# A change to a kernel

A Trainium2 kernel in raw Bass. Each change is traced through the code before it is run; then its result is given, and at the end why.

## The inputs

From the reference program:

~~~python
D_MODEL = 1024
BATCH = 1
SEQ = 512
DEPTH = 1
DEC_BATCH = 8
DEC_SEQ = 8
PAST_LEN = 4096
PAGE_SIZE = 128
N_HEADS = 8
HEAD_DIM = 64
D_ATTN = N_HEADS * HEAD_DIM
D_CONV = 512
CONV_W = 31
N_IDX_HEADS = 8
IDX_DIM = 32
TOPK_MAX = 256
D_FF = 2816
ROPE_THETA = 10000.0
EPS = 1e-6
Q_BLOCK = 128
IDX_W_SCALE = (N_IDX_HEADS * IDX_DIM) ** -0.5
SPLIT_SIZES = [D_CONV, D_CONV, D_ATTN, D_ATTN, D_ATTN, N_IDX_HEADS * IDX_DIM, IDX_DIM, N_IDX_HEADS, D_MODEL, D_MODEL]
P_IN = sum(SPLIT_SIZES)
SPLIT_AT = [int(i) for i in np.cumsum(SPLIT_SIZES)[:-1]]
kernel_name = "macaron_conv_dsa_hybrid_step"
_drawn_inputs = setup_inputs
def setup_inputs(seed: int = 0) -> dict:
    key = jax.random.key(seed)
    ks = jax.random.split(key, 32)
    n_pages = PAST_LEN // PAGE_SIZE
    n_phys = (DEC_BATCH * n_pages * 5) // 4
    def nrm(k, shape, scale):
        return jax.random.normal(k, shape, jnp.float32) * scale
    def gain(k, shape):
        return 1.0 + 0.05 * jax.random.normal(k, shape, jnp.float32)
    perm = jax.random.permutation(ks[6], n_phys)[:DEC_BATCH * n_pages]
    return {
        "x_prompt": nrm(ks[0], (BATCH, SEQ, D_MODEL), 1.0),
        "x_sample": nrm(ks[1], (DEC_BATCH, DEC_SEQ, D_MODEL), 1.0),
        "cache_k": nrm(ks[2], (DEPTH, n_phys, PAGE_SIZE, N_HEADS, HEAD_DIM), 1.0),
        "cache_v": nrm(ks[3], (DEPTH, n_phys, PAGE_SIZE, N_HEADS, HEAD_DIM), 1.0),
        "cache_idx_k": nrm(ks[4], (DEPTH, n_phys, PAGE_SIZE, IDX_DIM), 1.0),
        "state_conv": nrm(ks[5], (DEPTH, DEC_BATCH, CONV_W - 1, D_CONV), 0.5),
        "page_table": perm.reshape(DEC_BATCH, n_pages).astype(jnp.int32),
        "g_ffn1": gain(ks[7], (DEPTH, D_MODEL)),
        "w_ffn1_in": nrm(ks[8], (DEPTH, D_MODEL, 2 * D_FF), D_MODEL ** -0.5),
        "w_ffn1_out": nrm(ks[9], (DEPTH, D_FF, D_MODEL), D_FF ** -0.5),
        "g_mix": gain(ks[10], (DEPTH, D_MODEL)),
        "w_in": nrm(ks[11], (DEPTH, D_MODEL, P_IN), D_MODEL ** -0.5),
        "g_q": gain(ks[12], (DEPTH, HEAD_DIM)),
        "g_k": gain(ks[13], (DEPTH, HEAD_DIM)),
        "w_dw": nrm(ks[14], (DEPTH, CONV_W, D_CONV), CONV_W ** -0.5),
        "b_dw": nrm(ks[15], (DEPTH, D_CONV), 0.02),
        "g_cln": gain(ks[16], (DEPTH, D_CONV)),
        "b_cln": nrm(ks[17], (DEPTH, D_CONV), 0.02),
        "w_cout": nrm(ks[18], (DEPTH, D_CONV, D_MODEL), D_CONV ** -0.5),
        "w_aout": nrm(ks[19], (DEPTH, D_ATTN, D_MODEL), D_ATTN ** -0.5),
        "w_o": nrm(ks[20], (DEPTH, D_MODEL, D_MODEL), D_MODEL ** -0.5),
        "g_ffn2": gain(ks[21], (DEPTH, D_MODEL)),
        "w_ffn2_in": nrm(ks[22], (DEPTH, D_MODEL, 2 * D_FF), D_MODEL ** -0.5),
        "w_ffn2_out": nrm(ks[23], (DEPTH, D_FF, D_MODEL), D_FF ** -0.5),
    }
def setup_inputs(seed=0):
    import zlib
    import numpy as np
    out = dict(_drawn_inputs(seed))
    spreads = {}
    factors = {'g_q': 8.0, 'b_dw': 4.428, 'g_cln': 3.105, 'b_cln': 8.0, 'g_ffn2': 2.868}
    for name, (base, spread) in spreads.items():
        noise = np.random.default_rng([zlib.crc32(name.encode()), seed]).standard_normal(out[name].shape)
        drawn = base * np.exp(spread * noise) if base else spread * noise
        out[name] = __import__('jax').numpy.asarray(drawn.astype(out[name].dtype))
    for name, factor in factors.items():
        out[name] = (out[name] * factor).astype(out[name].dtype)
    return out
~~~

## The kernel

This version passes the check below. Parts that the changes do not touch are left out, as marked.

~~~python
from contextlib import ExitStack
import numpy as np
import concourse.bass as bass
from concourse import mybir
ALU = mybir.AluOpType
ACT = mybir.ActivationFunctionType
AX = mybir.AxisListType
F32 = mybir.dt.float32
F32R = mybir.dt.float32r
BF16 = mybir.dt.bfloat16
I32 = mybir.dt.int32
P = 128
D = 1024
SEQ, NSEQ, NEW = 512, 8, 8
NS = NSEQ * NEW
NT = NS + SEQ
HALF = NT // 2
KD = D // P
# ... lines 19 to 25 left out
DC = 512
# ... lines 27 to 33 left out
RING = 6
KV = 6
# ... lines 36 to 40 left out
COL_A, COL_B = 0, DC
COL_Q, COL_K, COL_V = 2 * DC, 2 * DC + DA, 2 * DC + 2 * DA
COL_I = 2 * DC + 3 * DA
NI = IH * ID + ID + IH
COL_GC = COL_I + NI
COL_GA = COL_GC + D
def block_cols(tb):
    return (0, P) if tb == 0 else (NS + P * (tb - 1), NS + P * tb)
def constants():
# ... lines 50 to 56 left out
    for name, d in (("rope", HD), ("ropei", ID)):
        half = d // 2
# ... lines 59 to 61 left out
    half, seq, qry = p % 32 // 16, 2 * (p // 32) + p % 16 // 8, p % 8
# ... lines 63 to 67 left out
    col = np.arange(32)
# ... lines 69 to 85 left out
def hybrid_step(nc, inp, con, out):
    ctx = ExitStack()
    with ctx:
        base0 = 16512
        used = {}
        def place(off, items):
            res = []
            for name, shape, dt in items:
                size = int(np.prod(shape[1:])) * (2 if dt == BF16 else 4)
                size = (size + 31) // 32 * 32
                assert off + size <= 229344, (name, off, size)
                res.append(nc.alloc_sbuf_tensor_at(name, list(shape), dt, offset=off))
                used[name] = (off, size)
                off += size
            return res, off
        (xT, h_hi, h_lo, w_raw, w_hi, w_lo, rstd, ident, ones, g1c, gmc, g2c, causal, ptile), arena = place(base0, [
            ("xT", (P, KD, NT), F32), ("h_hi", (P, KD, NT), F32R), ("h_lo", (P, KD, NT), F32R),
            ("w_raw", (P, 2, 1024), F32), ("w_hi", (P, 2, 1024), F32R), ("w_lo", (P, 2, 1024), F32R),
            ("rstd", (P, NT), F32), ("ident", (P, P), F32), ("ones", (P, P), F32),
            ("g1c", (P, KD), F32), ("gmc", (P, KD), F32), ("g2c", (P, KD), F32), ("causal", (P, P), F32),
            ("ptile", (P, 2), I32)])
# ... lines 107 to 111 left out
        (a_hi, a_lo, silu_g, prod_t), _ = place(arena, [
            ("a_hi", (P, KF, NT), F32R), ("a_lo", (P, KF, NT), F32R), ("silu_g", (P, 2, NT), F32), ("prod_t", (P, 2, NT), F32)])
        (sq, hf, xnat), _ = place(arena, [("sq", (P, KD, NT), F32), ("hf", (P, 3, NT), F32), ("xnat", (P, TB, D), F32)])
        (vns, vnp, qTp, kTp, qTs, kTs, iT, wisc, S, attT, idxT), m1 = place(arena, [
            ("vns", (NS, DA), F32), ("vnp", (P, 4, DA), F32), ("qTp", (P, KA, SEQ), F32), ("kTp", (P, KA, SEQ), F32),
            ("qTs", (P, KA, NS), F32), ("kTs", (P, KA, NS), F32), ("iT", (P, 3, NT), F32),
            ("wisc", (P, TB, IH), F32), ("S", (P, WIDTH), F32), ("attT", (P, KA, NT), F32), ("idxT", (P, 2, NS), I32)])
        (ring,), _ = place(used["vnp"][0], [("ring", (P, RING, 1024), F32)])
        (a1h, silu1, prod1), e_ = place(used["vnp"][0], [("a1h", (P, 8, SEQ), F32R), ("silu1", (P, 2, SEQ), F32), ("prod1", (P, 2, SEQ), F32)])
        assert e_ <= used["qTs"][0]
        (a1l,), _ = place(m1, [("a1l", (P, 8, SEQ), F32R)])
        (xs, hTs, tmps), e_ = place(used["S"][0], [("xs", (NS, D), F32), ("hTs", (P, KD, NS), F32), ("tmps", (NS, 512), F32)])
        assert e_ <= used["attT"][0]
        (xnp,), _ = place(used["h_hi"][0], [("xnp", (P, 4, D), F32)])
        (sqp,), _ = place(used["h_lo"][0], [("sqp", (P, KD, SEQ), F32)])
        (hfp,), _ = place(used["w_hi"][0], [("hfp", (P, 3, SEQ), F32)])
        (sq1,), e_ = place(used["vnp"][0], [("sq1", (P, KD, SEQ), F32)])
        assert e_ <= used["qTs"][0]
        (idxs, iros, qks, rt1s, rt2s), _ = place(m1, [
            ("idxs", (NS, 1, NI), F32), ("iros", (NS, 1, 12, ID), F32), ("qks", (NS, 2, DA), F32),
            ("rt1s", (NS, 2, H, 32), F32), ("rt2s", (NS, 2, H, 32), F32)])
        (U_p, yacc), _ = place(m1, [("U_p", (P, KC, CW - 1 + SEQ), F32), ("yacc", (P, KC, NT), F32)])
        (rp,), e_ = place(used["yacc"][0], [("rp", (P, 4, SEQ), F32)])
        (idxn,), _ = place(used["yacc"][0], [("idxn", (P, 4, NI), F32)])
        m2 = m1 + 4 * 2 * NT * 4
        assert e_ <= m2
# ... lines 138 to 149 stand in the diff
        (rt1, rt2), _ = place(used["qTp"][0], [("rt1", (P, 4, H, 32), F32), ("rt2", (P, 4, H, 32), F32)])
        (qrep,), _ = place(used["S"][0], [("qrep", (NS, IH, 4, ID), F32)])
        (ikT, qbd, wst, relud), _ = place(m2, [
            ("ikT", (P, 2, 32, P), F32), ("qbd", (P, NSEQ, 2, P), F32), ("wst", (P, NSEQ, 2, 2, 32), F32), ("relud", (P, 4, 512), F32)])
        (a_s, aTs), _ = place(used["qbd"][0], [("a_s", (NS, FF), F32), ("aTs", (P, KF, NS), F32)])
        (hns,), _ = place(used["a_s"][0], [("hns", (NS, D), F32)])
        (EQ, CUM, SEL), _ = place(m2, [("EQ", (P, WIDTH), F32), ("CUM", (P, WIDTH), F32), ("SEL", (P, WIDTH), F32)])
# ... lines 157 to 159 left out
        (RTi,), _ = place(used["S"][0], [("RTi", (P, 16, P), I32)])
        (adig, bdig, ohA, ohB), _ = place(m2, [
            ("adig", (P, 16, P), BF16), ("bdig", (P, 16, P), BF16), ("ohA", (P, 2, NPAGE, 16, 8), BF16), ("ohB", (P, 2, NPAGE, 16, 8), BF16)])
        (tmpi,), _ = place(used["ohA"][0], [("tmpi", (P, 16, P), I32)])
        (X, lblo, pgp), _ = place(used["ohB"][0] + used["ohB"][1], [("X", (P, NSEQ, P), F32), ("lblo", (P, 8, P), F32), ("pgp", (P, 64, 16), F32)])
        (bd,), _ = place(m2, [("bd", (P, P, 16), F32)])
        (dptb,), _ = place(used["ohA"][0] + used["tmpi"][1], [("dptb", (P, P, 16), F32)])
        (ptb, ptf, dpt, cend, prl, pgs), e_ = place(lookups, [
            ("ptb", (P, NSEQ * NPAGE), I32), ("ptf", (P, NSEQ * NPAGE), F32), ("dpt", (P, NSEQ * NPAGE), F32),
            ("cend", (P, 16), F32), ("prl", (P, 2, P), F32), ("pgs", (P, 2, NS), F32)])
        assert e_ <= used["attT"][0] + used["attT"][1]
        (kv, G, qb, kprod, sgb, U_s, nlog), _ = place(m2, [
            ("kv", (P, KV, 2, DA), F32), ("G", (P, 16, NS), F32), ("qb", (P, 4, DA), F32), ("kprod", (P, 2, DA), F32),
            ("sgb", (P, 2, NT), F32), ("U_s", (P, KC, NSEQ, CW - 1 + NEW), F32), ("nlog", (NS, H, NS), F32)])
        (L, zq), e_ = place(used["qb"][0], [("L", (NS, H, TOPK_S + NS), F32), ("zq", (P, 4, 2, 56), F32)])
        assert e_ <= used["sgb"][0]
        (pT, pnT, mz), e_ = place(used["L"][0], [("pT", (P, 2, H, NS), F32), ("pnT", (NS, H, NS), F32), ("mz", (P, 2, DA), F32)])
        assert e_ <= used["zq"][0]
        (conv_mean, ysq), _ = place(used["sgb"][0], [("conv_mean", (P, NT), F32), ("ysq", (P, KC, NT), F32)])
        (stn, unat), e_ = place(used["attT"][0], [("stn", (120, 2, DC), F32), ("unat", (P, 2, DC), F32)])
        assert e_ <= used["attT"][0] + used["attT"][1]
        (bias_new, m8, headmask, qsel), e_ = place(used["S"][0], [
            ("bias_new", (P, 3, SEQ), F32), ("m8", (P, 8), F32), ("headmask", (P, DA), F32), ("qsel", (P, 16), F32)])
        assert e_ <= used["attT"][0]
        (ropetp, ropeip, iro), e_ = place(used["attT"][0], [
            ("ropetp", (P, TB, HD), F32), ("ropeip", (P, TB, ID), F32), ("iro", (P, 4, 12, ID), F32)])
        assert e_ <= used["attT"][0] + used["attT"][1]
        (pTp, gpack), e_ = place(used["iT"][0], [("pTp", (P, 2, 4, P), F32), ("gpack", (P, KC, NS), F32)])
        assert e_ <= used["wisc"][0]
        (Lp, Pp, mzb), e_ = place(used["h_lo"][0], [("Lp", (P, 2, SEQ), F32), ("Pp", (P, 4, SEQ), F32), ("mzb", (P, 2, DA), F32)])
# ... lines 190 to 199 left out
        def S_(name):
            if name not in sems:
                sems[name] = ctx.enter_context(nc.semaphore(name))
            return sems[name]
# ... lines 204 to 214 stand in the diff
        ROOT = {"sample 1": 1, "prompt 1": 2, "sample 2": 3, "qk sample": 4, "prompt 2": 5, "q": 6, "k": 7, "conv": 8, "all 3": 9}
# ... lines 216 to 218 left out
            return U1 + 4 * i + 8 * (i // 4)
# ... lines 220 to 226 stand in the diff
            return 16 * (n // 16) + 4 * (n % 4) + n % 16 // 4
        KEYS = [v for v, c in ((57, 1), (58, 2), (60, 2), (61, 1), (62, 2), (63, 1), (64, 2), (65, 1), (66, 2), (67, 3)) for n in range(c)]
        KEYS += [UA + n for n in range(4)] + [UA + 4 + n * 2 // 5 for n in range(10)] + [UA + 9 + n // 2 for n in range(6)]
        KEYS += [UA + 12 + n * 2 // 5 for n in range(10)]
# ... lines 231 to 233 left out
        def gather_after(n):
            if n < KV:
                return 0
            if n < NS:
                return KEYS[n - KV] + 2
            if n < NS + KV:
                return max(KEYS[n - KV] + 2, KEYS[NS - 1])
            return None
# ... lines 242 to 245 left out
        win_v = inp["w_in"].rearrange("o (k p) n -> p (o k) n", p=P)
        @block.sync
        def _(sp):
# ... lines 249 to 256 left out
            def load(u, src, slot, n):
                sp.wait_ge(S_("lo_ready"), u + 1)
                sp.sem_inc(S_("turns"), 1)
                dst = w_raw[:, slot, 0:n]
                sp.dma_start(dst.rearrange("p (k n) -> p k n", k=src.shape[1]), src).then_inc(S_(f"raw{slot}"), 16)
            def ffn(u0, w1, w2):
                v1 = w1.rearrange("o (k p) n -> p (o k) n", p=P)
                v2 = w2.rearrange("o (k p) n -> p (o k) n", p=P)
                with sp.Fori(0, FF // 256) as i:
                    for j in range(4):
                        load(u0 + 4 * i + j, v1[:, 4 * (j % 2):4 * (j % 2) + 4, bass.ds(i * 256 + (j // 2) * FF, 256)], j % 2, 1024)
                with sp.Fori(0, 2) as i:
                    for j in range(12):
                        k0 = 4 * (j % 6)
                        k1 = min(k0 + 4, KF)
                        load(u0 + 44 + 12 * i + j, v2[:, k0:k1, bass.ds(i * 512 + (j // 6) * 256, 256)], j % 2, (k1 - k0) * 256)
# ... lines 273 to 293 left out
            sent = [0]
            def queries(u):
                while sent[0] < NS and (u >= in_unit(9) + 4 if sent[0] < 4 else KEYS[sent[0] - 4] + 3 <= u):
                    if sent[0] == 0:
                        sp.wait_ge(S_("nat_stored"), 1)
                        sp.wait_ge(S_("idxT_ready"), 1)
                    query_load(sent[0])
                    sent[0] += 1
            for t, (i0, i1) in enumerate(THIRDS):
                for i in range(i0, i1):
                    for j in range(4):
                        c = i * 256 + (j // 2) * FF
                        load(in_unit(i) + j, f1[:, 4 * (j % 2):4 * (j % 2) + 4, c:c + 256], j % 2, 1024)
                        queries(in_unit(i) + j)
                for cg in range(4):
                    for q in range(2):
                        k0 = 8 * t + 4 * q
# ... lines 311 to 355 stand in the diff
            with sp.Fori(0, 3) as i:
                load(2 * i + (UM + 2), vc[:, :, bass.ds(i * 256 + 256, 256)], 0, 1024)
                load(2 * i + (UM + 3), va[:, :, bass.ds(i * 256 + 256, 256)], 1, 1024)
# ... lines 359 to 369 left out
        def _(pe):
# ... lines 371 to 375 left out
            def unit(u, slot, x_hi, x_lo, kc0, nk, half, first, last, between=None):
                pe.wait_ge(S_("lo_ready"), u + 3)
                hi = w_hi[:, slot, 0:nk * 256].rearrange("p (k n) -> p k n", k=nk)
                lo = w_lo[:, slot, 0:nk * 256].rearrange("p (k n) -> p k n", k=nk)
                for m in range(2):
                    if m and between:
                        between()
                    for k in range(nk):
                        for w, x, fst in ((hi, x_hi, True), (hi, x_lo, False), (lo, x_hi, False)):
                            for hf_ in range(2):
                                mm = pe.matmul(ps[:, 4 * half + 2 * m + hf_, 0:HALF], w[:, k, m * P:(m + 1) * P],
                                               x[:, kc0 + k, hf_ * HALF:(hf_ + 1) * HALF],
                                               start=(first and k == 0 and fst), stop=(last and k == nk - 1 and w is lo))
                mm.then_inc(S_("unit_used"), 1)
# ... lines 390 to 402 left out
            def stream_mm(bank, nk, n, x, k0, first, last):
                i = n_ring[0]
                pe.wait_ge(S_(f"ring{i % RING}"), 16 * (i // RING + 1))
                wt = ring[:, i % RING, 0:nk * n].rearrange("p (k n) -> p k n", k=nk)
# ... lines 407 to 411 left out
            def prompt_unit(u, x_hi, x_lo, c0, kc0, nk, half, first, last):
                pe.wait_ge(S_("lo_ready"), u + 3)
                hi = w_hi[:, u % 2, 0:nk * 256].rearrange("p (k n) -> p k n", k=nk)
                lo = w_lo[:, u % 2, 0:nk * 256].rearrange("p (k n) -> p k n", k=nk)
# ... lines 416 to 421 left out
            def ffn(f, u0, ping0, pong0, hbase):
                pe.wait_ge(S_("h_ready"), hbase + 4)
                with pe.Fori(0, FF // 256) as i:
                    pe.wait_ge(S_("ping_free"), i + (ping0 + 1))
                    for j in range(4):
                        if j == 1:
                            pe.wait_ge(S_("h_ready"), hbase + KD)
                        if j == 2:
                            pe.wait_ge(S_("pong_free"), i + (pong0 + 1))
                        unit(4 * i + (u0 + j), j % 2, h_hi, h_lo, 4 * (j % 2), 4, j // 2, j % 2 == 0, j % 2 == 1)
                pe.wait_ge(S_("act_ready"), KF * (f + 1))
                with pe.Fori(0, 2) as i:
                    for j in range(12):
                        if j == 0:
                            pe.wait_ge(S_("ping_free"), i + (ping0 + 12))
                        if j == 6:
                            pe.wait_ge(S_("pong_free"), i + (pong0 + 12))
                        k0 = 4 * (j % 6)
                        unit(12 * i + (u0 + 44 + j), j % 2, a_hi, a_lo, k0, min(4, KF - k0), j // 6, j % 6 == 0, j % 6 == 5)
# ... lines 441 to 655 left out
            for g, n in enumerate((NI, DA, DA, DA)):
                for j in range(4):
# ... lines 658 to 662 left out
                    pe.wait_ge(S_(f"ring{i % RING}"), 16 * (i // RING + 1))
                    wt = wn[:, SLOT[(4 * g + j) % 6], 0:2 * n].rearrange("p (k n) -> p k n", k=2)
                    for b in range(4):
                        s = 4 * g + b
                        if j == 0 and s >= 8:
# ... lines 668 to 674 stand in the diff
                    if g == 2:
# ... lines 676 to 680 left out
            def mix_unit(n):
# ... lines 682 to 685 left out
                if n == 6:
# ... lines 687 to 693 stand in the diff
                    pe.wait_ge(S_("mz_ready"), g - 1)
                for c in range(2):
                    for a in (a0, a0 + 1):
                        n = NS + 2 * b + a - a0
                        if c == 0:
                            pe.wait_ge(S_(f"kv_in{n % KV}"), 32 * (n // KV + 1))
# ... lines 700 to 732 left out
            def qk_turn():
                pe.wait_ge(S_("qk_ready"), 3)
                for f in range(8):
                    if f >= 2:
                        pe.wait_ge(S_("qkT_evac"), f + 1)
# ... lines 738 to 744 stand in the diff
                    logits_turn()
# ... lines 746 to 821 left out
            with pe.Fori(0, 2) as i:
                for half in range(2):
                    pe.wait_ge(S_("o_free"), 2 * i + (half + 1))
                    unit(4 * i + (UO + 2 * half), 0, m_hi, m_lo, 0, 4, half, True, False)
                    unit(4 * i + (UO + 2 * half + 1), 1, m_hi, m_lo, 4, 4, half, False, True)
            norm_sums(2)
            ffn(1, U2, C_FFN - 1, C_FFN - 1, 2 * KD + 1)
            pe.wait_ge(S_("pong_free"), C_FFN + 13)
            for tb in range(TB):
                n = NS if tb == 0 else P
                c0 = 0 if tb == 0 else NS + P * (tb - 1)
# ... lines 833 to 840 left out
        def _(act):
# ... lines 842 to 860 left out
            def ffn(u0, ping0, f):
                with act.Fori(0, FF // 256) as i:
                    h0 = u0 // 2
                    split_hi(4 * i + (u0 + 1), 1, k=2 * i + h0)
                    split_hi(4 * i + (u0 + 2), 0, k=2 * i + (h0 + 1))
                    act.wait_ge(S_("unit_used"), 4 * i + (u0 + 4))
                    act.wait_ge(S_("prod_taken"), 2 * i + (22 * f + 1))
                    for m in range(2):
                        ins = act.activation(halves(silu_g[:, m, :]), pair_ps(0, m), ACT.Silu)
                        ins.then_inc(S_("silu_ready" if m == 0 else "ping_free"), 1)
                    split_hi(4 * i + (u0 + 3), 1, k=2 * i + (h0 + 1))
                    split_hi(4 * i + (u0 + 4), 0, k=2 * i + (h0 + 2))
                for i in range(2):
                    h0 = u0 // 2 + 22
                    for j in range(1, 13):
                        if i == 0 or j < 12:
                            split_hi(12 * i + (u0 + 44 + j), j % 2, n=512 if j % 6 == 5 else 1024, k=6 * i + (h0 + j // 2))
# ... lines 878 to 881 left out
            def hi(u):
                split_hi(u, u % 2, n=usize(u), k=u // 2)
# ... lines 884 to 900 left out
            def prompt_norm(n, h_f):
                act.wait_ge(S_("ms_ready"), ROOT[f"prompt {n + 1}"])
                act.activation(rstd[:, NS:NT], rstd[:, NS:NT], ACT.Sqrt).then_inc(S_("root_ready"), 1)
                for k in range(KD):
                    act.wait_ge(S_("hf_ready"), KD * n + k + 1)
                    act.activation(h_hi[:, k, NS:NT], h_f(k), ACT.Copy).then_inc(S_("hhi_ready"), 1)
# ... lines 907 to 932 left out
# ... lines 933 to 939 stand in the diff
            act.wait_ge(S_("iT_done"), 1)
            act.activation(iT[:, :, 0:NS], ps[:, 4, 0:3 * NS].rearrange("p (j n) -> p j n", j=3), ACT.Copy).then_inc(S_("iT_evac"), 1)
            act.wait_ge(S_("ms_ready"), ROOT["qk sample"])
            act.activation(small[0:NS, 8:24], small[0:NS, 8:24], ACT.Sqrt).then_inc(S_("root_ready"), 1)
            act.wait_ge(S_("iT_evac"), 1)
            for j in range(2):
                act.activation(iTp[:, j, :].rearrange("p (a h b) -> p a h b", a=4, h=2),
                               iT[:, j, 0:NS].rearrange("p (a b) -> p a b", a=4).unsqueeze(2).to_broadcast([P, 4, 2, 16]), ACT.Copy).then_inc(S_("iTp_ready"), 1)
# ... lines 948 to 960 left out
            for t, (i0, i1) in enumerate(THIRDS):
# ... lines 962 to 973 left out
                for n in range(1, 9 if t < 2 else 8):
                    hi(out_unit(t, 0) + n)
            act.wait_ge(S_("ping_free"), 17)
# ... lines 977 to 983 stand in the diff
                    act.activation(iT[:, :, NS + P * b:NS + P * (b + 1)], ps[:, 4 + b, 0:3 * P].rearrange("p (j n) -> p j n", j=3), ACT.Copy)\
                        .then_inc(S_("iT_evac"), 1)
            def relu(first, last):
                for t in range(first, last):
# ... lines 988 to 990 left out
# ... lines 991 to 1010 stand in the diff
                    act.activation(dst[:, b, :], ps[:, (4 * g + b) % 8, 0:n], ACT.Copy).then_inc(S_("nat_evac"), 1)
            def sigmoid(half):
                for m in range(2):
                    act.activation(halves(sgb[:, m, :]), pair_ps(half, m), ACT.Sigmoid).then_inc(S_("sgb_ready" if m == 0 else "mix_free"), 1)
            def fill(b):
# ... lines 1016 to 1019 left out
# ... lines 1020 to 1035 stand in the diff
            qk_root(0)
# ... lines 1037 to 1050 stand in the diff
                act.wait_ge(S_("mix_free"), i + 3)
                act.dma_start(gate_dram[i:i + 1, :, :].rearrange("o p n -> p (o n)"), sgb[:, :, :].rearrange("p m n -> p (m n)"))\
                    .then_inc(S_("gate_saved"), 16)
                if i == 2:
                    act.wait_ge(S_("logitsT_done"), 2)
                    act.activation(pT[:, :, :, :], ps[:, 5:7, :].rearrange("p c (h q) -> p c h q", h=H), ACT.Copy).then_inc(S_("probsT_evac"), 1)
                    act.activation(pnT[:, :, :], ps[0:NS, 7, :].rearrange("p (h q) -> p h q", h=H), ACT.Copy).then_inc(S_("probsT_evac"), 1)
# ... lines 1058 to 1061 left out
                if i == 4:
                    for f in range(8):
                        w, b = f // 4, f % 4
                        act.wait_ge(S_("qkT_done"), f + 2)
                        act.activation((kTp if w else qTp)[:, :, P * b:P * (b + 1)], ps[:, 6 + f % 2, :].rearrange("p (j n) -> p j n", j=4), ACT.Copy)\
                            .then_inc(S_("qkT_evac"), 1)
# ... lines 1068 to 1073 stand in the diff
                    act.activation(U_s[:, j, 4 * b:4 * b + 4, 0:CW - 1], ps[:, b, j * 120:(j + 1) * 120].rearrange("p (s t) -> p s t", s=4),
                                   ACT.Copy).then_inc(S_("us_state"), 1)
            act.wait_ge(S_("unat_done"), 1)
            act.activation(unat[:, 0, :], ps[:, 2, :], ACT.Copy).then_inc(S_("unat_evac"), 1)
            act.activation(unat[0:NS, 1, :], ps[0:NS, 3, :], ACT.Copy).then_inc(S_("unat_evac"), 1)
# ... lines 1079 to 1116 left out
            for k in range(KC):
                act.wait_ge(S_("xc_ready"), k + 1)
                act.activation(ysq[:, k, :], yacc[:, k, :], ACT.Square).then_inc(S_("ln_in"), 1)
            act.wait_ge(S_("ms_ready"), ROOT["conv"])
            act.activation(rstd[:, :], rstd[:, :], ACT.Sqrt).then_inc(S_("root_ready"), 1)
            for k in range(KC):
# ... lines 1123 to 1129 stand in the diff
            act.wait_ge(S_("o_free"), 2 + 4)
# ... lines 1131 to 1134 left out
        def _(dve):
# ... lines 1136 to 1145 left out
            def split_lo(u, slot, n=1024):
                dve.wait_ge(S_("hi_ready"), u + 1)
                dve.tensor_tensor(w_lo[:, slot, 0:n], w_raw[:, slot, 0:n], w_hi[:, slot, 0:n].bitcast(F32), ALU.subtract)\
                    .then_inc(S_("lo_ready"), 1)
            def norm(n, gain):
                dve.wait_ge(S_("sums_ready"), 5)
                dve.tensor_scalar(halves(rstd[:, :]), ps[:, 0:2, 0:HALF], 1.0 / D, EPS, ALU.mult, ALU.add).then_inc(S_("ms_ready"), 1)
                dve.wait_ge(S_("root_ready"), ROOT["all 3"])
                lk(dve.reciprocal(rstd[:, :], rstd[:, :]))
                def low(k):
                    dve.wait_ge(S_("hhi_ready"), KD * n + (n > 0) + k + 1)
                    dve.tensor_tensor(h_lo[:, k, :], hf[:, k % 3, :], h_hi[:, k, :].bitcast(F32), ALU.subtract).then_inc(S_("h_ready"), 1)
                for k in range(KD):
                    if k >= 3:
                        dve.wait_ge(S_("h_ready"), KD * n + (n > 0) + k - 2)
                    dve.scalar_tensor_tensor(out=hf[:, k % 3, :], in0=xT[:, k, :], scalar=gain[:, k:k + 1], in1=rstd[:, :], op0=ALU.mult, op1=ALU.mult)\
                        .then_inc(S_("hf_ready"), 1)
                    if k:
                        low(k - 1)
                low(KD - 1)
                dve.wait_ge(S_("h_ready"), KD * (n + 1) + (n > 0))
            def ffn(u0, f):
                with dve.Fori(0, FF // 256) as i:
                    for j in range(1, 5):
                        split_lo(4 * i + (u0 + j), j % 2)
                    dve.wait_ge(S_("unit_used"), 4 * i + (u0 + 6))
                    dve.wait_ge(S_("ping_free"), i + (C_FFN + 1))
# ... lines 1173 to 1225 left out
            def prompt_norm(n, gain, bank, h_f):
                dve.wait_ge(S_("sums_ready"), n + 1)
                dve.tensor_scalar(rstd[:, NS:NT], ps[:, bank, :], 1.0 / D, EPS, ALU.mult, ALU.add).then_inc(S_("ms_ready"), 1)
                dve.wait_ge(S_("root_ready"), ROOT[f"prompt {n + 1}"])
                lk(dve.reciprocal(rstd[:, NS:NT], rstd[:, NS:NT]))
                def low(k):
                    dve.wait_ge(S_("hhi_ready"), KD * n + (n > 0) + k + 1)
                    dve.tensor_tensor(h_lo[:, k, NS:NT], h_f[:, k % 3, :], h_hi[:, k, NS:NT].bitcast(F32), ALU.subtract).then_inc(S_("h_ready"), 1)
                for k in range(KD):
                    if k >= 3:
                        dve.wait_ge(S_("h_ready"), KD * n + (n > 0) + k - 2)
                    dve.scalar_tensor_tensor(out=h_f[:, k % 3, :], in0=xT[:, k, NS:NT], scalar=gain[:, k:k + 1], in1=rstd[:, NS:NT], op0=ALU.mult, op1=ALU.mult)\
                        .then_inc(S_("hf_ready"), 1)
                    if k:
                        low(k - 1)
                low(KD - 1)
                dve.wait_ge(S_("h_ready"), KD * (n + 1) + (n > 0))
# ... lines 1243 to 1285 left out
            dve.wait_ge(S_("ring_used"), n0 + 4)
# ... lines 1287 to 1289 left out
            dve.wait_ge(S_("iro_ready"), 1)
# ... lines 1291 to 1298 stand in the diff
                lk(fold(qks[:, g, :] if g < 2 else vns[:, :], 1 + g, DA))
            msq = small[0:NS, 8:24]
            qk_squares(qks[:, :, :].rearrange("p b (h d) -> p (b h) d", d=HD), rt1s[:, :, :, :].rearrange("p b h d -> p (b h) d"), msq, small[0:NS, 24:40])\
                .then_inc(S_("ms_ready"), 1)
# ... lines 1303 to 1366 left out
            def u_part(pr, m):
# ... lines 1368 to 1372 left out
                link(dve.tensor_tensor(U_p[:, ch, CW - 1:CW - 1 + HALF - NS], sg[:, 0, NS:HALF], a[:, 0, NS:HALF], ALU.mult))
                dve.tensor_tensor(U_p[:, ch, CW - 1 + HALF - NS:CW - 1 + SEQ], sg[:, 1, :], a[:, 1, :], ALU.mult).then_inc(S_("u_ready"), 1)
# ... lines 1375 to 1381 stand in the diff
# ... lines 1382 to 1552 left out
            dve.tensor_scalar(rstd[:, NS:NT], ps[:, 0, :], 1.0 / D, EPS, ALU.mult, ALU.add).then_inc(S_("ms_ready"), 1)
# ... lines 1554 to 1566 stand in the diff
            dve.tensor_copy(iro[:, :, 9:12, :], iro[:, :, 8:9, :].to_broadcast([P, 4, 3, ID])).then_inc(S_("iro_ready"), 1)
# ... lines 1568 to 1600 left out
            def prompt_qk(w):
                src, g = ((qn, gqb), (kn, gkb))[w]
                dve.wait_ge(S_("nat_evac"), 4 * (w + 2))
                v = src[:, :, :].rearrange("p b (h d) -> p (b h) d", d=HD)
                qk_squares(v, rt1[:, :, :, :].rearrange("p b h d -> p (b h) d"), msq, rt2[:, 0, 0:1, :].rearrange("p a b -> p (a b)"))\
                    .then_inc(S_("ms_ready"), 1)
                dve.wait_ge(S_("root_ready"), ROOT["qk"[w]])
# ... lines 1608 to 1610 left out
                v4 = src[:, :, :].rearrange("p b (h two d) -> p b h two d", two=2, d=32)
                cs = [ropetp[:, 1:TB, c:c + 32].unsqueeze(2).to_broadcast([P, 4, H, 32]) for c in (0, 32)]
# ... lines 1613 to 1619 stand in the diff
            u_pair(1)
# ... lines 1621 to 1626 left out
            dve.tensor_tensor(L[:, :, :], L[:, :, :], mx.unsqueeze(2).to_broadcast([NS, H, TOPK_S + NS]), ALU.subtract).then_inc(S_("shift_ready"), 1)
# ... lines 1628 to 1744 left out
        def _(pool):
# ... lines 1746 to 1779 left out
            def lo(u):
                split_lo(u, u % 2, usize(u))
# ... lines 1782 to 1796 left out
            sent = [0]
            def gather():
                n = sent[0]
                if n >= KV:
                    if n - KV < NS:
                        pool.wait_ge(S_("kv_used"), n - KV + 1)
                    else:
                        pool.wait_ge(S_("pv_used"), n - KV - NS + 1)
                t = n if n < NS else value_token(n - NS)
                for c in range(2):
                    pool.indirect_dma_start(kv[:, n % KV, c, :], None, rows[n // NS], bass.IndirectOffsetOnAxis(ap=idxT[:, c, t:t + 1], axis=0))\
                        .then_inc(S_(f"kv_in{n % KV}"), 16)
                sent[0] += 1
# ... lines 1810 to 1812 left out
            for n in range(KV):
                gather()
            pool.dma_start(ropetp[:, :, :], con["rope"]).then_inc(S_("rope_in"), 16)
# ... lines 1816 to 1836 stand in the diff
            pool.wait_ge(S_("pturn_done"), 32)
            pool.wait_ge(S_("att_group"), 4)
            for k in range(KC):
                pool.wait_ge(S_("swish_ready"), k + 1)
# ... lines 1841 to 1847 stand in the diff
                split_lo(u, u % 2, 1024)
# ... lines 1849 to 1858 left out
def kernel(**inputs):
# ... lines 1860 to 1863 left out
    for name in _IN:
# ... lines 1865 to 1868 left out
        inp[name] = nc.dram_tensor(name, a.shape, mybir.dt.from_np(a.dtype), kind="ExternalInput").ap()
# ... lines 1870 to 1877 left out
~~~

## The check

Each version is built for the chip and then run in the instruction-level simulator with its race detector on. The run must end, and the outputs must be finite and agree with the reference within bounds. A version can fail by a data race, a semaphore race, a deadlock, NaN or inf, wrong values, a read of memory that it has not written, or a refusal by the build. The simulator fills memory that was never written with NaN and refuses most reads of bytes that still belong to an earlier tile.

## Change 1, to the kernel above

~~~diff
--- before.py
+++ after.py
@@ -138,12 +138,7 @@
         (kn,), _ = place(used["yacc"][0], [("kn", (P, 4, DA), F32)])
         (gate_c,), _ = place(used["h_hi"][0], [("gate_c", (P, 4, 2, NT), F32)])
         (wn,), _ = place(used["w_raw"][0], [("wn", (P, 6, 1024), F32)])
-        (h32a,), e_ = place(used["U_p"][0], [("h32a", (P, 4, SEQ), F32)])
-        assert e_ <= used["yacc"][0]
-        (h32b,), e_ = place(used["vnp"][0], [("h32b", (P, 4, SEQ), F32)])
-        assert e_ <= used["qTp"][0]
-        def h32(k):
-            return (h32a if k < 4 else h32b)[:, k % 4, :]
+        (h32,), _ = place(used["h_lo"][0], [("h32", (P, KD, NT), F32)])
         (c_hi, c_lo), _ = place(used["h_lo"][0], [("c_hi", (P, KC, NT), F32R), ("c_lo", (P, KC, NT), F32R)])
         (ikn,), _ = place(m1, [("ikn", (P, PAGE * ID), F32)])
         (qn,), _ = place(used["kTp"][0], [("qn", (P, 4, DA), F32)])
@@ -204,11 +199,10 @@
         block = ctx.enter_context(nc.Block())
         U_FFN = KD // 4 * 2 * (FF // 256) + 4 * 6
         U1, UA = 0, U_FFN
-        UB = UA
-        NATIVE, N_RING = 16, 82
+        NATIVE, N_RING = 40, 82
         SLOT = (4, 1, 3, 5, 0, 2)
-        UG = UB + 8
-        UM = UG + 16
+        NB, NG = 16, 24
+        UM = UA
         UO = UM + 8
         U2 = UO + 8
         C_FFN = 11 + 6
@@ -220,7 +214,7 @@
         def out_unit(t, cg):
             return U1 + 4 * THIRDS[t][1] + 8 * t + 2 * cg
         def usize(u):
-            if u == UA - 1 or (UA > u >= out_unit(2, 0) and u % 2):
+            if (UA > u >= out_unit(2, 0) and u % 2):
                 return 512
             return 1024
         def value_token(n):
@@ -311,45 +305,39 @@
                         k1 = min(k0 + 4, KF)
                         load(out_unit(t, cg) + q, f2[:, k0:k1, cg * 256:cg * 256 + 256], q, (k1 - k0) * 256)
                         queries(out_unit(t, cg) + q)
+            def native_load(m, src, n):
+                if m >= 6:
+                    sp.wait_ge(S_("ring_used"), N_RING + m - 5)
+                elif m in (1, 4):
+                    sp.wait_ge(S_("lo_ready"), UA + (2 if m == 1 else 1))
+                else:
+                    sp.wait_ge(S_("unit_used"), UA + (1 if m in (0, 5) else 2))
+                sp.dma_start(wn[:, SLOT[m % 6], 0:n].rearrange("p (k n) -> p k n", k=src.shape[1]), src).then_inc(S_(f"ring{(N_RING + m) % RING}"), 16)
+                queries(UA + m)
             for g, (col, n) in enumerate(((COL_I, NI), (COL_Q, DA), (COL_K, DA), (COL_V, DA))):
                 for j in range(4):
-                    m = 4 * g + j
-                    if m >= 6:
-                        sp.wait_ge(S_("ring_used"), N_RING + m - 5)
-                    elif m in (1, 4):
-                        sp.wait_ge(S_("lo_ready"), UA + (2 if m == 1 else 1))
-                    else:
-                        sp.wait_ge(S_("unit_used"), UA + (1 if m in (0, 5) else 2))
-                    sp.dma_start(wn[:, SLOT[m % 6], 0:2 * n].rearrange("p (k n) -> p k n", k=2), win_v[:, 2 * j:2 * j + 2, col:col + n])\
-                        .then_inc(S_(f"ring{(N_RING + m) % RING}"), 16)
-                    queries(UA + m)
-            u = UB
-            for pr in range(2):
-                for col in (COL_B, COL_A):
-                    for j in range(2):
-                        if u < UB + 2:
-                            sp.wait_ge(S_("ring_used"), N_RING + (11 if u == UB else 14))
-                        load(u, win_v[:, 4 * j:4 * j + 4, col + 256 * pr:col + 256 * pr + 256], u % 2, 1024)
-                        queries(u + NATIVE)
-                        u += 1
-            def gate_load(n):
-                col, i, j = (COL_GC, COL_GA)[n // 8], n % 8 // 2, n % 2
-                load(UG + n, win_v[:, 4 * j:4 * j + 4, col + 256 * i:col + 256 * i + 256], j, 1024)
-                queries(UG + n + NATIVE)
-            for n in range(16):
-                gate_load(n)
-                if n == 8:
+                    native_load(4 * g + j, win_v[:, 2 * j:2 * j + 2, col:col + n], 2 * n)
+            for m in range(NB, NATIVE):
+                n = m - NG
+                if n < 0:
+                    col = ((COL_B, COL_A)[m % 4 // 2]) + 256 * ((m - NB) // 4)
+                else:
+                    col = (COL_GC, COL_GA)[n // 8] + 256 * (n % 8 // 2)
+                native_load(m, win_v[:, 4 * (m % 2):4 * (m % 2) + 4, col:col + 256], 1024)
+                if n == 10:
                     sp.wait_ge(S_("qk_ready"), 3)
                     for b in range(4):
                         for key, src in (("k_", kn[:, b, :]), ("v_", vnp[:, b, :]), ("ik_", iro[:, b, 8, :])):
                             sp.dma_start(out[key + "prompt"][P * b:P * (b + 1)], src).then_inc(S_("kv_out"), 16)
-                if n == 11:
+                if n == 13:
                     sp.wait_ge(S_("kv_out"), 16 * 12)
                     for b in range(2):
                         sp.dma_start(stn[:, b, :], inp["state_conv"][0, 4 * b:4 * b + 4].rearrange("s t c -> (s t) c")).then_inc(S_("state_in"), 16)
             vc = inp["w_cout"].rearrange("o (k p) n -> p (o k) n", p=P)
             va = inp["w_aout"].rearrange("o (k p) n -> p (o k) n", p=P)
+            sp.wait_ge(S_("ring_used"), N_RING + 35)
             load(UM, vc[:, :, 0:256], 0, 1024)
+            sp.wait_ge(S_("ring_used"), N_RING + 38)
             load(UM + 1, va[:, :, 0:256], 1, 1024)
             sp.wait_ge(S_("gate_saved"), 16 * 9)
             sp.dma_start(gate_c[:, :, :, :].rearrange("p i m n -> p i (m n)"), gate_dram.rearrange("(g i) p n -> g p i n", g=2)[0]).then_inc(S_("gate_c_in"), 16)
@@ -668,7 +656,7 @@
                             pe.wait_ge(S_("nat_evac"), s - 7)
                         for k in range(2):
                             kk = 2 * j + k
-                            mm = pe.matmul(ps[:, s % 8, 0:n], h32(kk)[:, P * b:P * b + P], wt[:, k, :], start=(kk == 0), stop=(kk == KD - 1))
+                            mm = pe.matmul(ps[:, s % 8, 0:n], h32[:, kk, NS + P * b:NS + P * b + P], wt[:, k, :], start=(kk == 0), stop=(kk == KD - 1))
                         if j == 3 and b < 3:
                             mm.then_inc(S_("nat_done"), 1)
                     mm.then_inc(S_("ring_used"), 1)
@@ -687,7 +675,17 @@
                     pe.wait_ge(S_("u_ready"), 2)
                 if n >= 8 and n % 2 == 0:
                     pe.wait_ge(S_("mix_free"), n // 2 - 2)
-                unit(UB + n, n % 2, h_hi, h_lo, 4 * (n % 2), 4, 1 if n in (2, 3, 6, 7) else 0, n % 2 == 0, n % 2 == 1)
+                i = N_RING + NB + n
+                half = 1 if n in (2, 3, 6, 7) else 0
+                pe.wait_ge(S_(f"ring{i % RING}"), 16 * (i // RING + 1))
+                wt = wn[:, SLOT[(NB + n) % 6], :].rearrange("p (k n) -> p k n", k=4)
+                for m in range(2):
+                    for k in range(4):
+                        for hf_ in range(2):
+                            mm = pe.matmul(ps[:, 4 * half + 2 * m + hf_, 0:HALF], wt[:, k, m * P:(m + 1) * P],
+                                           h32[:, 4 * (n % 2) + k, hf_ * HALF:(hf_ + 1) * HALF],
+                                           start=(n % 2 == 0 and k == 0), stop=(n % 2 == 1 and k == 3))
+                mm.then_inc(S_("ring_used"), 1)
             def values(b):
                 g, r, a0 = b // 8, b % 8 // 2, 2 * (b % 2)
                 if b % 8 < 2 and g >= 2:
@@ -738,7 +736,6 @@
                     for j in range(KA):
                         mm = pe.transpose(ps[:, 6 + f % 2, j * P:(j + 1) * P], (qn, kn)[f // 4][:, f % 4, j * P:(j + 1) * P], ident[:, :])
                     mm.then_inc(S_("qkT_done"), 1)
-            pe.wait_ge(S_("h_ready"), 2 * KD + 1)
             for n in range(24):
                 mix_unit(n)
                 if n == 9:
@@ -933,7 +930,7 @@
             act.wait_ge(S_("hsT_done"), 2)
             act.activation(xT[:, :, 0:NS], ps[:, 6, :].rearrange("p (k n) -> p k n", k=KD), ACT.Copy).then_inc(S_("x1T_evac"), 1)
             act.wait_ge(S_("hTs_ready"), 2)
-            act.activation(h_hi[:, :, 0:NS], hTs[:, :, :], ACT.Copy).then_inc(S_("hhi_ready"), 1)
+            act.activation(h32[:, :, 0:NS], hTs[:, :, :], ACT.Copy).then_inc(S_("hhi_ready"), 1)
             act.wait_ge(S_("h_ready"), KD)
             hi(0)
             hi(1)
@@ -977,7 +974,8 @@
             act.wait_ge(S_("pong_free"), 17)
             for k in range(KD):
                 act.activation(sq1[:, k, :], xT[:, k, NS:NT], ACT.Square).then_inc(S_("sq_ready"), 1)
-            prompt_norm(1, h32)
+            act.wait_ge(S_("ms_ready"), ROOT["prompt 2"])
+            act.activation(rstd[:, NS:NT], rstd[:, NS:NT], ACT.Sqrt).then_inc(S_("root_ready"), 1)
             def evac_i():
                 for b in range(4):
                     act.wait_ge(S_("iT_done"), b + 3)
@@ -991,20 +989,14 @@
                     if t >= 4:
                         act.wait_ge(S_("pscore_used"), t - 3)
                     act.activation(rp[:, t % 4, 0:nk], ps[:, 4 + t % 4, 0:nk], ACT.Relu).then_inc(S_("prelu_ready"), 1)
-            def first_hi(u):
-                act.wait_ge(S_("ring_used"), N_RING + (12 if u == UB else 15))
-                hi(u)
             for g, (dst, n) in enumerate(((idxn, NI), (qn, DA), (kn, DA), (vnp, DA))):
                 if g == 2:
                     evac_i()
                     for j in range(3):
                         relu(8 * j, 8 * j + 8)
                     act.wait_ge(S_("pscore_used"), 24)
-                if g == 3:
-                    first_hi(UB)
-                    act.wait_ge(S_("h_ready"), 2 * KD + 1)
                 for b in range(4):
-                    if b < 3 and g < 3:
+                    if b < 3:
                         act.wait_ge(S_("nat_done"), 3 * g + b + 1)
                     else:
                         act.wait_ge(S_("ring_used"), N_RING + 4 * g + 4)
@@ -1020,16 +1012,10 @@
                 act.activation(zq[:, 2 * (b % 2):2 * (b % 2) + 2, :, 24:32], pT[:, :, :, t:t + 5:4].rearrange("p c h a -> p a c h"), ACT.Copy)\
                     .then_inc(S_("zq_ready"), 1)
             for pr in range(2):
-                for j in range(1, 5):
-                    if pr == 0 and j == 1:
-                        first_hi(UB + 1)
-                    else:
-                        hi(UB + 4 * pr + j)
-                    if j == 2:
-                        act.wait_ge(S_("unit_used"), UB + 4 * pr + 4)
-                        if pr == 1:
-                            act.wait_ge(S_("u_ready"), 2)
-                        sigmoid(0)
+                act.wait_ge(S_("ring_used"), N_RING + NB + 4 * pr + 2)
+                if pr == 1:
+                    act.wait_ge(S_("u_ready"), 2)
+                sigmoid(0)
             def qk_root(w):
                 act.wait_ge(S_("ms_ready"), ROOT["qk"[w]])
                 act.activation(small[:, 8:8 + 4 * H], small[:, 8:8 + 4 * H], ACT.Sqrt).then_inc(S_("root_ready"), 1)
@@ -1037,14 +1023,12 @@
             act.wait_ge(S_("u_ready"), 4)
             act.activation(gpack[:, :, :].rearrange("p k (s t) -> p k s t", s=NSEQ), U_s[:, :, :, CW - 1:CW - 1 + NEW], ACT.Copy).then_inc(S_("us_state"), 1)
             for i in range(8):
-                hi(2 * i + UG + 1)
-                hi(2 * i + UG + 2)
                 if i == 1:
                     act.wait_ge(S_("shift_ready"), 1)
                     act.activation(L[:, :, :], L[:, :, :], ACT.Exp, scale=HD ** -0.5).then_inc(S_("exp_ready"), 1)
                 if i == 2:
                     qk_root(1)
-                act.wait_ge(S_("unit_used"), 2 * i + (UG + 4))
+                act.wait_ge(S_("ring_used"), N_RING + NG + 2 * i + 2)
                 act.wait_ge(S_("gate_saved"), 16 * i + 16)
                 sigmoid(0)
                 act.wait_ge(S_("sgb_ready"), i + 3)
@@ -1068,6 +1052,10 @@
                 if i >= 3:
                     fill(2 * i - 4)
                     fill(2 * i - 3)
+            act.wait_ge(S_("ring_used"), N_RING + 39)
+            hi(UM)
+            act.wait_ge(S_("ring_used"), N_RING + NATIVE)
+            hi(UM + 1)
             for b in range(2):
                 act.wait_ge(S_("st_done"), b + 1)
                 for j in range(KC):
@@ -1123,7 +1111,7 @@
                 act.wait_ge(S_("xc_ready"), KC + k + 1)
                 act.activation(yacc[:, k, :], yacc[:, k, :], ACT.Silu, bias=bcln[:, k:k + 1]).then_inc(S_("swish_ready"), 1)
             h0 = UM // 2
-            for j in range(1, 9):
+            for j in range(2, 9):
                 split_hi(UM + j, j % 2, k=h0 + j // 2)
             for j in range(1, 9):
                 split_hi(UO + j, j % 2, k=(UO + j) // 2)
@@ -1291,8 +1279,6 @@
             settle()
             dve.wait_ge(S_("x1T_evac"), 1)
             dve.tensor_copy(qrep[:, :, :, :], iros[:, 0, 0:8, :].unsqueeze(2).to_broadcast([NS, IH, 4, ID])).then_inc(S_("qrep_ready"), 1)
-            dve.wait_ge(S_("hhi_ready"), KD + 1)
-            dve.tensor_tensor(h_lo[:, :, 0:NS], hTs[:, :, :], h_hi[:, :, 0:NS].bitcast(F32), ALU.subtract).then_inc(S_("h_ready"), 1)
             dve.wait_ge(S_("qrep_ready"), 1)
             for g in range(3):
                 dve.wait_ge(S_("ring_used"), n0 + 8 + 4 * g)
@@ -1375,7 +1361,7 @@
             def u_pair(pr):
                 dve.wait_ge(S_("sgb_ready"), pr + 1)
                 dve.wait_ge(S_("mix_free"), pr + 1)
-                dve.wait_ge(S_("unit_used"), UB + 4 * pr + 6)
+                dve.wait_ge(S_("ring_used"), N_RING + NB + 4 * pr + 4)
                 for m in range(2):
                     u_part(pr, m)
                 dve.wait_ge(S_("u_ready"), 2 * pr + 2)
@@ -1554,13 +1540,10 @@
             dve.wait_ge(S_("root_ready"), ROOT["prompt 2"])
             lk(dve.reciprocal(rstd[:, NS:NT], rstd[:, NS:NT]))
             for k in range(KD):
-                dve.scalar_tensor_tensor(out=h32(k), in0=xT[:, k, NS:NT], scalar=gmc[:, k:k + 1], in1=rstd[:, NS:NT], op0=ALU.mult, op1=ALU.mult)\
+                dve.scalar_tensor_tensor(out=h32[:, k, NS:NT], in0=xT[:, k, NS:NT], scalar=gmc[:, k:k + 1], in1=rstd[:, NS:NT], op0=ALU.mult, op1=ALU.mult)\
                     .then_inc(S_("hf_ready"), 1)
             dve.wait_ge(S_("hf_ready"), 2 * KD)
             keys(UA, UA + 4)
-            for k in range(KD):
-                dve.wait_ge(S_("hhi_ready"), KD + 1 + k + 1)
-                dve.tensor_tensor(h_lo[:, k, NS:NT], h32(k), h_hi[:, k, NS:NT].bitcast(F32), ALU.subtract).then_inc(S_("h_ready"), 1)
             dve.wait_ge(S_("rope_in"), 64)
             dve.wait_ge(S_("nat_evac"), 4)
             index_rope(idxn[:, :, :], iro, rt1[:, :, :, :], rt2[:, :, :, :], ropeip, P, 1, 4)
@@ -1613,7 +1596,7 @@
                 rope(v4[:, :, :, 0, :], v4[:, :, :, 1, :], v4[:, :, :, 0, :], v4[:, :, :, 1, :], cs[0], cs[1], rt1[:, :, :, :], rt2[:, :, :, :])
                 dve.sem_inc(S_("qk_ready"), 1)
             keys(UA + 12, UM + NATIVE)
-            dve.wait_ge(S_("ring_used"), N_RING + NATIVE)
+            dve.wait_ge(S_("ring_used"), N_RING + NB)
             link(dve.memset(U_p[:, :, 0:CW - 1], 0.0))
             u_pair(0)
             prompt_qk(0)
@@ -1816,21 +1799,10 @@
             pool.dma_start(ropeip[:, :, :], con["ropei"]).then_inc(S_("rope_in"), 16)
             pool.dma_start(headmask[:, :], con["headmask"]).then_inc(S_("hm_in"), 16)
             pool.dma_start(qsel[:, :], con["qsel"]).then_inc(S_("hm_in"), 16)
-            while sent[0] < 48:
+            while sent[0] < NS + KV:
                 gather()
-            pool.wait_ge(S_("lo_ready"), UB + 2)
-            for u in range(UB, UM + 1):
-                if u < UB + 2:
-                    pool.wait_ge(S_("ring_used"), N_RING + (13 if u == UB else 16))
-                lo(u)
-                while sent[0] < NS + KV and gather_after(sent[0]) <= u + NATIVE:
-                    gather()
-                if u == UG + 1:
-                    pool.wait_ge(S_("logits_ready"), NS + 1)
-                    pool.memset(zq[:, :, :, :], 0.0).then_inc(S_("zq_zero"), 1)
-                if u >= UG + 8:
-                    while sent[0] < min(NS + KV + 2 * (u - UG - 7), 2 * NS):
-                        gather()
+            pool.wait_ge(S_("logits_ready"), NS + 1)
+            pool.memset(zq[:, :, :, :], 0.0).then_inc(S_("zq_zero"), 1)
             while sent[0] < 2 * NS:
                 gather()
             gates = gate_dram.rearrange("(g i) p n -> g p i n", g=2)
@@ -1841,7 +1813,9 @@
                 pool.tensor_copy(c_hi[:, k, :], yacc[:, k, :]).then_inc(S_("chi_ready"), 1)
                 pool.wait_ge(S_("chi_ready"), k + 1)
                 pool.tensor_tensor(c_lo[:, k, :], yacc[:, k, :], c_hi[:, k, :].bitcast(F32), ALU.subtract).then_inc(S_("c_ready"), 1)
-            for u in range(UM + 1, UO + 1):
+            pool.wait_ge(S_("lo_ready"), UM + 2)
+            pool.wait_ge(S_("ring_used"), N_RING + NATIVE)
+            for u in range(UM, UO + 1):
                 if u == UM + 1:
                     pool.wait_ge(S_("t_ready"), KA)
                     pool.dma_start(gate_a[:, :, :, :].rearrange("p i m n -> p i (m n)"), gates[1]).then_inc(S_("gate_in"), 16)
~~~

### Trace

1. The hunks, in order.
- a. `h32` becomes one (P, KD, NT) F32 tensor over `h_lo`; `h32a`, `h32b` go.
- b. NATIVE 16→40, NB=16, NG=24, UM=UA; UB, UG go; UO, U2 drop by 24.
- c. `usize` loses `u == UA - 1`.
- d. SP: `native_load` for m=0..39 into `wn` slots; stores at n==10, state at n==13; two `ring_used` waits before loads UM, UM+1.
- e. PE native matmuls read `h32[:, kk, NS+...]`.
- f. PE `mix_unit`: plain matmuls from `wn` and `h32`, incrementing `ring_used`.
- g. PE loses `h_ready >= 2*KD+1`.
- h. ACT writes `h32[:, :, 0:NS]` instead of `h_hi`.
- i. ACT: `prompt_norm(1)` reduced to the Sqrt.
- j. ACT: `first_hi` and an `h_ready` wait go; `nat_done` wait also for g=3.
- k. ACT sigmoids wait on `ring_used`; `hi(UM)`, `hi(UM+1)` added; later `split_hi` from j=2.
- l. DVE: nine `h_lo` subtractions go; `u_pair` and the memset wait on `ring_used`; `h32` written at NS:NT.
- m. POOL: the `lo` loop goes; new waits; `split_lo` from UM.

2. Constants. NT=576, HALF=288, U_FFN=2·2·11+24=68, so UA=UM=68, UO=76, U2=84. `out_unit(2,0)` is 44+16=60, so u=67 is odd and at least 60; `usize(67)` stays 512. Hunk c alters nothing.

3. The moved write in h. Who else holds those bytes at that point? `h32`, `h_lo` and `sqp` all start at `used["h_lo"][0]`. A row k of `h32` spans 576·4=2304 bytes; the write covers bytes 2304k..2304k+255 for k=0..7. `sqp` is (P, KD, SEQ), 2048 bytes per row, contiguous over 0..16383. So k=0 hits `sqp` row 0, k=1 (2304..2559) hits row 1, k=7 (16128..16383) hits row 7. Every piece lies inside `sqp`. Against `h_lo`, the same layout keeps columns 0:NS apart from NS:NT, which FFN1 of the prompt uses.

4. When is `sqp` live? ROOT orders "sample 1":1, "prompt 1":2, "sample 2":3, so the prompt's first root comes before the sample's second root. The ACT write sits behind `act.wait_ge(S_("hTs_ready"), 2)`, the second sample norm. In DVE's `prompt_norm`, the `ms_ready` increment follows `sums_ready >= 1`, and `h_lo[:, k, NS:NT]` is written afterwards, over `sqp`. So `sqp` is consumed before `ms_ready` reaches 2, and `hTs` of "sample 2" follows root 3. The lines that write and read `sqp` are left out. The printed ordering puts them earlier than the new write.

5. The old counterpart was `h_hi[:, :, 0:NS]`, over `xnp`, and DVE wrote `h_lo[:, :, 0:NS]` itself. The reader of `h32[:, :, 0:NS]` is now the PE in `mix_unit`, hf_=0 covering columns 0:288. The direct wait `h_ready >= 17` is removed. Is there another chain? ACT writes it, then later issues the Sqrt with `root_ready`, DVE waits `root_ready >= 5` and increments `hf_ready`. ACT's later `iT_evac`, `nat_evac` increments also follow in ACT's queue. The Trainium skill, "PSUM — Partial Sum Buffer", says the ScalarE queue is strict FIFO and engine-attached increments fire on completion; it does not state that an earlier ACT write has completed then. ACT waits on `hhi_ready` nowhere in the printed lines. DVE's `prompt_norm(0)` waits `hhi_ready >= 8` at most; whether the copy is among those eight depends on position: the old DVE wait was `KD+1`, so the copy is the ninth. The only printed wait for 9 is removed. The next printed wait is in `norm`, far later. The write-to-read edge rests on ACT queue order alone, which is a suspected race.

6. `hhi_ready` counts. Old: 8 (norm 0), 1 (sample copy), 8 (`prompt_norm(1)`) =17 before the last norm; `norm(2)` waits `KD*2+1+k+1` = 18..25, which agrees. New: `prompt_norm(1, h32)` is replaced by the Sqrt only, so 9 stand before the last norm and 17 after it. With n=2, `low(0)` would wait for 18 and never get it.

7. `h_ready` counts. Old: 8, then 1, then 8 =17 = `2*KD+1`; the last norm adds 8 to 25. New: both DVE blocks are removed, leaving 8 before the last norm. PE still calls `ffn(1, U2, C_FFN - 1, C_FFN - 1, 2 * KD + 1)`, a printed line the diff does not touch. It waits `h_ready >= 17+4 = 21`, then `17+8 = 25`. The increments available: 8 from `prompt_norm(0)`, 8 from `norm`, total 16. The diff adds no increment of `h_ready`. The call of `norm` is left out, but the diff shows every change, so its argument is as before. With n=2: k=0 and k=1 issue `hf_ready`, then `low(0)` waits `hhi_ready >= 18` with 9 plus at most 8 available; ACT can give only as many as `hf_ready` allows. DVE stops there on every schedule, and PE stops at 21.

8. `hf_ready`: DVE still increments it 8 times, reaching 16; unchanged. `unit_used` and `lo_ready`: 24 units vanish and UM falls by 24, so numbering is continuous. `hi_ready` likewise: `hi(UM)` is unit 68 after 67.

9. `wn` slots. `wn` covers `w_raw` (0,1), `w_hi` (2,3), `w_lo` (4,5). Load m waits `ring_used >= 82+m-5`, i.e. unit m-6 done, the same slot. Last users: slot 0 is m%6=4, m=34, done at 82+35; slot 1 is m=37, 82+38; both match SP. Slot 2 is m=35, slot 3 m=38, slot 4 m=36, slot 5 m=39. `hi(UM)` writes slot 2 after 82+39, `hi(UM+1)` slot 3 after 82+40, POOL waits 82+40. All covered. `load(UM+1)` needs `lo_ready >= 70`, which is the level that units up to 67 give (POOL waits UM+2=70 too).

10. `ring_used` for consumers. Unit n of `mix_unit` raises it to 98+n+1. Sigmoid pr=0 waits 100 (n=1), pr=1 waits 104 (n=5); `u_pair(0)` 102 (n=3), `u_pair(1)` 106; gate i waits 106+2i+2: 108 for n=9, 122 for n=23. Each matches its pair. The memset waits 98 as before. `nat_done` for g=3 needs 10..12, given by `j == 3 and b < 3`.

11. Removed ACT wait `h_ready >= 17` before g=3 protected `h32b` under `vnp`; `h32b` is gone. `Lp`, `Pp`, `mzb`, `c_hi` lie over `h_lo`, now read by PE until unit 23. `mzb` sits at 12288..16383, within `h32` rows 5 to 7; `values` begins during the gate units, since `fill` runs from i=2. The old units read `h_lo` over the same span, and the writer of `mzb` is left out; `mz` elsewhere serves `values`. No finding from printed lines.

12. POOL order. Gathers up to n=69 wait `kv_used` up to 64, from DVE `keys`, which runs to `UM+NATIVE`=108 before the memset, above every KEYS value. The SP `queries(UA+m)` matches the old `u + NATIVE` numbering. Later gathers wait `pv_used` before `split_lo(UM)`, while PE's values need only `kv_in` and `zq`. SP's `load(UM+1)` does not need POOL's `split_lo(UM)`. No cycle shows here.

13. Weighing. The shortfall of step 6 and 7 is certain: `hhi_ready` cannot reach 18 and `h_ready` cannot reach 21. The race of step 5 would come earlier, but depends on how same-engine order is credited through later ACT increments, and many ACT instructions lie between. A deadlock in the last norm and second FFN is the forecast, with a data race as the runner-up.

Verdict before the run: it deadlocks (chance of passing: 3 in 100).

### Result

The version deadlocked.

~~~text
DeadlockException: Deadlock detected!
simulate(): machine quiescent with 23 timeline(s) still parked — deadlock:
  core 0 I-10168: parked on SemWait { wait: SyncWait { sync_type: semaphore, id: 217, ant_name: Some("hhi_ready"), wait_mode: sem_ge_imm, wait_value: Some(18), wait_reg: None }, receive_overhead_ns: 7 }
  core 0 I-11461: parked on SemWait { wait: SyncWait { sync_type: semaphore, id: 96, ant_name: Some("barrier_Pool_Activation_PE_DVE_SP_gather"), wait_mode: sem_ge_imm, wait_value: Some(4), wait_reg: None }, receive_overhead_ns: 8 }
  core 0 I-5475: parked on SemWait { wait: SyncWait { sync_type: semaphore, id: 159, ant_name: Some("h_ready"), wait_mode: sem_ge_imm, wait_value: Some(21), wait_reg: None }, receive_overhead_ns: 12 }
[cut]
~~~

## Trying a fix

Steps 6 and 7: the first parked line is DVE's `low(0)` in the last `norm`, wanting `hhi_ready` 18; the third is PE's `ffn(1, ...)`, wanting `h_ready` 21. Both bases must drop. Step 5's missing write-to-read edge is mended by a PE wait for 9.

~~~diff
--- before.py
+++ after.py
@@ -737,4 +737,5 @@
                         mm = pe.transpose(ps[:, 6 + f % 2, j * P:(j + 1) * P], (qn, kn)[f // 4][:, f % 4, j * P:(j + 1) * P], ident[:, :])
                     mm.then_inc(S_("qkT_done"), 1)
+            pe.wait_ge(S_("hhi_ready"), KD + 1)
             for n in range(24):
                 mix_unit(n)
@@ -823,5 +824,5 @@
                     unit(4 * i + (UO + 2 * half + 1), 1, m_hi, m_lo, 4, 4, half, False, True)
             norm_sums(2)
-            ffn(1, U2, C_FFN - 1, C_FFN - 1, 2 * KD + 1)
+            ffn(1, U2, C_FFN - 1, C_FFN - 1, KD)
             pe.wait_ge(S_("pong_free"), C_FFN + 13)
             for tb in range(TB):
@@ -1142,9 +1143,9 @@
                 lk(dve.reciprocal(rstd[:, :], rstd[:, :]))
                 def low(k):
-                    dve.wait_ge(S_("hhi_ready"), KD * n + (n > 0) + k + 1)
+                    dve.wait_ge(S_("hhi_ready"), KD + k + 2)
                     dve.tensor_tensor(h_lo[:, k, :], hf[:, k % 3, :], h_hi[:, k, :].bitcast(F32), ALU.subtract).then_inc(S_("h_ready"), 1)
                 for k in range(KD):
                     if k >= 3:
-                        dve.wait_ge(S_("h_ready"), KD * n + (n > 0) + k - 2)
+                        dve.wait_ge(S_("h_ready"), KD + k - 2)
                     dve.scalar_tensor_tensor(out=hf[:, k % 3, :], in0=xT[:, k, :], scalar=gain[:, k:k + 1], in1=rstd[:, :], op0=ALU.mult, op1=ALU.mult)\
                         .then_inc(S_("hf_ready"), 1)
@@ -1152,5 +1153,5 @@
                         low(k - 1)
                 low(KD - 1)
-                dve.wait_ge(S_("h_ready"), KD * (n + 1) + (n > 0))
+                dve.wait_ge(S_("h_ready"), 2 * KD)
             def ffn(u0, f):
                 with dve.Fori(0, FF // 256) as i:
~~~

The last norm then waits `hhi_ready` 10 to 17 and `h_ready` 9 to 16, and PE waits 12 and 16, all within the increments left. The new PE wait for `hhi_ready` 9 needs only the sample copy. The main risks are a left-out wait that still uses the old totals and a race over `h_lo` or `wn` that the deadlock hid; they keep the odds moderate. Chance of passing: 72 in 100.

The patched version passed the check.

The run confirms the lowered counts in the simulator; the patched version was not run on a chip. The PE wait for `hhi_ready` 9 was not tested alone. "Step 5's missing write-to-read edge" overstates: ACT's copy precedes its `nat_evac` increments, for which PE waits. The wait likely adds order beyond need. DVE's `h_ready` waits are 9 to 13, then 16. No part of the change is given up.

## Why change 1 failed

The rule comes from the code: a `wait_ge` value must be reachable by the increments that remain. Before the change, ACT's `prompt_norm(1, h32)` and DVE's two `h_lo` subtraction blocks supplied the counts that these waits include. A chip would hang too; the Trainium skill, "Debugging Trainium Hangs", lists unsatisfiable semaphore waits as a cause.

The trace in hindsight. The forecast was right. Steps 6 and 7 decided it, giving both parked values. They took n=2 and ACT's eight copies from left-out lines; the message confirms the value for n=2.

Step 12 is false in saying that PE's values need only `kv_in` and `zq`: the printed `values` also has `pe.wait_ge(S_("mz_ready"), g - 1)` when `b % 8 < 2 and g >= 2`. This did not bear on the result.

The failing run reported no race on `h32[:, :, 0:NS]`, the suspicion of step 5, before it stopped in the last norm. The patched version has a direct PE wait there, so its pass does not test that suspicion. Steps 4 and 11 rested on left-out lines for `sqp` and `mzb`; neither fault appeared.

To carry over. When a raw Bass change removes instructions that carry `then_inc`, recount each such semaphore to the end of the kernel. Compare every later absolute `wait_ge` value, in untouched lines and call arguments too, with the new totals.
